# A change to a kernel

A Trainium2 kernel in Tile. Each change is traced through the code before it is run; then its result is given, and at the end why.

## The inputs

From the reference program:

~~~python
D_MODEL = 1024
BATCH = 1
SEQ = 256
DEPTH = 2
N_MIXERS = 2
N_POOL_LAYERS = (DEPTH + 1) // 2
N_DN_LAYERS = DEPTH // 2
RMS_EPS = 1e-6
POOL_WINDOWS = (2, 4, 8, 16)
POOL_GROUPS = len(POOL_WINDOWS)
POOL_GROUP_DIM = D_MODEL // POOL_GROUPS
DN_HEAD_DIM = 128
DN_HEADS = D_MODEL // DN_HEAD_DIM
DN_KEY_DIM = DN_HEADS * DN_HEAD_DIM
DN_CONV = 4
DN_CHUNK = 64
DN_IN_DIM = 4 * DN_KEY_DIM + 2 * DN_HEADS
DENSE_FF = 2816
N_EXPERTS = 8
TOP_K = 2
EXPERT_FF = 3584
DEPTH_2 = 1
MEM_LEN = 256
HD = 64
SB_HEADS = 8
FOX_HEADS = 8
MEM_HEADS = 4
MEM_HD = 128
D_SB = SB_HEADS * HD
D_FOX = FOX_HEADS * HD
D_MEM = MEM_HEADS * MEM_HD
N_BRANCH = 3
D_FF = 4 * D_MODEL
BLOCK_Q = 128
EPS = 1e-6
NEG_INF = -1e30
SPLITS = (D_SB, D_SB, D_SB, D_FOX, D_FOX, D_FOX, FOX_HEADS, D_MEM, N_BRANCH * D_MODEL)
D_IN = sum(SPLITS)
_drawn_inputs = setup_inputs
def setup_inputs(seed=0):
    out = dict(first_inputs(seed))
    for name, value in second_inputs(seed + 1).items():
        if name != "x":
            out[name + "_2"] = value
    return out
def setup_inputs(seed=0):
    import zlib
    import numpy as np
    out = dict(_drawn_inputs(seed))
    spreads = {}
    factors = {'g_mix_norm_2': 5.423,
     'g_mem_norm_2': 8.0,
     'g_fox_q_2': 8.0,
     'g_fox_k_2': 8.0,
     'g_mem_q_2': 8.0,
     'g_mem_k_2': 8.0,
     'g_mlp_norm_2': 9.36}
    for name, (base, spread) in spreads.items():
        noise = np.random.default_rng([zlib.crc32(name.encode()), seed]).standard_normal(out[name].shape)
        drawn = base * np.exp(spread * noise) if base else spread * noise
        out[name] = __import__('jax').numpy.asarray(drawn.astype(out[name].dtype))
    for name, factor in factors.items():
        out[name] = (out[name] * factor).astype(out[name].dtype)
    return out
~~~

## The kernel

This version passes the check below. Parts that the changes do not touch are left out, as marked.

~~~python
import math
from contextlib import ExitStack, contextmanager, nullcontext
import numpy as np
import concourse.bass as bass
import concourse.tile as tile
from concourse import mybir
# ... lines 7 to 12 stand in the diff
AX = mybir.AxisListType
PSUM = bass.MemoryType.PSUM
D = 1024
NT = 256
KD = D // 128
FF0 = 2816
FF1 = 4096
NE = 8
FE = 3584
FC = 896
RAW_D = 3072
RAW_M = 4608
FIRST_M = (1792, 1792)
SPARE_1 = []
# ... lines 27 to 33 stand in the diff
OFF_SBQ, OFF_SBK, OFF_SBV = 0, 512, 1024
OFF_FQ, OFF_FK, OFF_FV = 1536, 2048, 2560
OFF_FL, OFF_MQ, OFF_GT = 3072, 3080, 3592
def tblk(name, c0, k=KD, w=128):
    return (name, "t", c0, k, w)
def nrow(name, r0, c0, w, k=1):
    return (name, "n", r0, c0, w, k)
# ... lines 41 to 48 left out
def plan_first():
    u = [nrow("pool_w_in", k, 0, D) for k in range(KD)]
# ... lines 51 to 53 left out
    u += [tblk("dn_w_in", 4096, KD, 16)]
    for c0 in (0, 512):
        u += [nrow("w_mem_kv_2", k, c0, 512, 2) for k in range(0, KD, 2)]
# ... lines 57 to 62 left out
    u += [nrow("dn_w_out", k, 0, D) for k in range(KD)]
    return u
def plan_moe():
    u = []
    n = NE * 4
    for i in range(n + 1):
        if i < n:
            e, c = divmod(i, 4)
            for w in ("moe_w_gate", "moe_w_up"):
                u += [(w, "e", e, k, c * FC, FC) for k in range(KD)]
        if i:
            e, c = divmod(i - 1, 4)
            u += [("moe_w_down", "e", e, c * 7 + k, 0, D) for k in range(7)]
    return u
def plan_second():
    w = "w_in_2"
    u = [tblk(w, OFF_FL, KD, 8)]
    def nat(c0):
        return [nrow(w, j, c0, 512, 2) for j in range(0, KD, 2)]
# ... lines 82 to 95 left out
    u += [nrow("w_out_2", k, 0, D) for k in range(KD)]
# ... lines 97 to 108 left out
def pack_tiles(units, cap, first=()):
    tiles, cur, n = [], [], 0
    for u in units:
        c = unit_cols(u)
        if n + c > (first[len(tiles)] if len(tiles) < len(first) else cap):
            tiles.append((cur, n))
            cur, n = [], 0
        cur.append(u)
        n += c
    tiles.append((cur, n))
    return tiles
def lay_unit(inp, u):
    w = inp[u[0]][0]
    kind = u[1]
    if kind == "t":
        _, _, c0, k, n = u
        return w[:k * 128, c0:c0 + n].reshape(k, 128, n).transpose(1, 0, 2).reshape(128, k * n)
    if kind == "n":
        _, _, r0, c0, n, k = u
# ... lines 128 to 130 left out
    _, _, e, r, c0, n = u
    return w[e, r * 128:(r + 1) * 128, c0:c0 + n]
def lay_stream(inp, units, cap, first=()):
    tiles = pack_tiles(units, cap, first)
# ... lines 135 to 172 left out
def band_const():
# ... lines 174 to 176 left out
    for g, w in enumerate((2, 4, 8, 16)):
        cnt = np.minimum(t + 1, w)
        for sc in range(2):
            d = t - (s + sc * 128)
            out[:, g, sc] = ((d >= 0) & (d < w)) * 1.0 - (d == 0) * cnt
    return out.reshape(128, 2048)
def small_cols(inp):
# ... lines 184 to 192 left out
    parts["rw"] = inp["moe_router_w"][0].reshape(KD, 128, NE).transpose(1, 0, 2).reshape(128, KD * NE)
# ... lines 194 to 198 left out
def lay_inputs(inputs):
# ... lines 200 to 204 left out
    return {
# ... lines 206 to 208 left out
        "small": np.ascontiguousarray(np.concatenate([sm[n] for n, _ in SMALL_COLS], axis=1)),
        "cst": np.concatenate([v for v in const_cols().values()], axis=1),
# ... lines 211 to 216 left out
def cs(c):
    return slice(c * 128, (c + 1) * 128)
class Stream:
    def __init__(self, kb, units, src, cap, wsp, first=(), spare=()):
        self.kb, self.src, self.cap, self.wsp = kb, src, cap, wsp
        self.raw = None
        self.tiles = pack_tiles(units, cap, first)
        self.units = units
        self.where = []
        for i, (us, n) in enumerate(self.tiles):
            c = 0
            for u in us:
                self.where.append((i, c))
                c += unit_cols(u)
        self.offs = [0]
        for _, n in self.tiles:
            self.offs.append(self.offs[-1] + n)
# ... lines 234 to 237 left out
    def load(self, pieces=1):
# ... lines 239 to 242 left out
        r = self.raw.tile([128, self.cap], F32, name="raw")
        step = n // pieces
        for c in range(0, n, step):
            ap = bass.AP(tensor=self.src.tensor, offset=self.src.offset + self.offs[i] * 128 + c,
                         ap=[[n, 128], [1, step]])
            self.kb.nc.sync.dma_start(r[:, c:c + step], ap)
        self.loaded[i] = r
        self.next_load += 1
    def nxt(self, expect=None):
        nc = self.kb.nc
        u = self.units[self.i]
        assert expect is None or u[0] == expect, (u, expect)
        t, c = self.where[self.i]
        self.i += 1
        while self.next_load <= t:
            self.load()
        n = unit_cols(u)
        raw = self.loaded[t][:, c:c + n]
        hi = self.wsp.tile([128, 1024], F32R, name="whi")
        lo = self.wsp.tile([128, 1024], F32R, name="wlo")
        eng = nc.gpsimd if self.i in self.spare else nc.vector
        with self.kb.held():
            nc.scalar.copy(hi[:, :n], raw)
            eng.tensor_tensor(lo[:, :n], raw, hi[:, :n].bitcast(F32), op=OP.subtract)
        return hi, lo
class KB:
# ... lines 269 to 276 stand in the diff
    def setup(self, wsp):
        nc, I = self.nc, self.I
        enter, pool = self.ctx.enter_context, self.pool
        self.cp = enter(pool("consts"))
        self.hp = enter(pool("hres"))
        self.gp = enter(pool("gp"))
        self.sp = enter(pool("small", 2))
# ... lines 284 to 293 left out
        self.C = {}
# ... lines 295 to 298 left out
        m = sum(w for _, w in SMALL_COLS)
        st = self.cp.tile([128, m], F32, name="smallc")
# ... lines 301 to 304 left out
        self.st = Stream(self, plan_first(), I["w_first"], RAW_D, self.wsp, spare=SPARE_1)
# ... lines 306 to 315 left out
    def row(self, i):
        g = self.gp.tile([128, D], F32, name="grow", bufs=2)
# ... lines 318 to 320 left out
    def mm3(self, out, l, r, first, last):
        mm = self.nc.tensor.matmul
        mm(out, l[0], r[0], start=first, stop=False)
        mm(out, l[0], r[1], start=False, stop=False)
        mm(out, l[1], r[0], start=False, stop=last)
    def split_ps(self, hi, lo, ps):
        self.last_hi = self.nc.scalar.copy(hi, ps)
# ... lines 328 to 339 stand in the diff
    def held(self):
        if self.pins[2] <= 0:
            yield
            return
        self.pins[2] -= 1
        with self.tc.issue_after(self.pins[0].ins), self.tc.issue_after(self.pins[1].ins):
            yield
    @contextmanager
    def behind(self):
        with self.tc.issue_after(self.last_hi.ins), self.tc.issue_after(self.last_lo.ins):
            yield
    def guess(self, y, x):
        self.nc.vector.tensor_scalar(y.bitcast(I32), x.bitcast(I32), -0.5, float(0x5F3759DF), op0=OP.mult, op1=OP.add)
    def rsqrt(self, x, pool, cols, name="rq"):
        V = self.nc.vector
# ... lines 355 to 357 left out
        for _ in range(3):
            V.tensor_tensor(t, y, y, op=OP.mult)
            V.scalar_tensor_tensor(t, t, -0.5, x, op0=OP.mult, op1=OP.mult)
            V.scalar_tensor_tensor(y, t, 1.5, y, op0=OP.add, op1=OP.mult)
        return y
    def rsqrt1(self, x, name):
        V, pool = self.nc.vector, self.sp
        m = pool.tile([128, 1], F32, name=name + "m")
        t = pool.tile([128, 1], F32, name=name + "t")
        y = pool.tile([128, 1], F32, name=name)
        self.guess(y, x)
        V.tensor_scalar(m, x, -0.5, None, op0=OP.mult)
        for _ in range(3):
            V.scalar_tensor_tensor(t, y, m, y, op0=OP.mult, op1=OP.mult)
# ... lines 372 to 388 stand in the diff
        r = r or self.r
        xn = dst or pool.tile([128, 2, D], F32, name=name)
        hi = (tpool or pool).tile([128, KD, NT], F32R, name=tname + "h")
        lo = (tpool or pool).tile([128, KD, NT], F32R, name=tname + "l")
        for c in range(2):
          with self.soon((P0, P1)[c]):
            for q in range(2):
# ... lines 396 to 403 stand in the diff
                self.split_ps(hi[:, 4 * q:4 * q + 4, c * 128:(c + 1) * 128],
                              lo[:, 4 * q:4 * q + 4, c * 128:(c + 1) * 128], p)
        return xn, (hi, lo)
    def lin_t(self, st, xT, out, name, k=KD):
        w = st.nxt(name)
        for j in range(k):
            self.mm3(out, (w[0][:, j * 128:(j + 1) * 128], w[1][:, j * 128:(j + 1) * 128]),
                     (xT[0][:, j], xT[1][:, j]), j == 0, j == k - 1)
    def rows_acc(self, ws, xs, acc, first, last):
        for c in range(2):
            for i, (w, x) in enumerate(zip(ws, xs)):
                for n in range(2):
                    self.mm3(acc[c][n], (x[0][:, c * 128:(c + 1) * 128], x[1][:, c * 128:(c + 1) * 128]),
                             (w[0][:, n * 512:(n + 1) * 512], w[1][:, n * 512:(n + 1) * 512]),
                             first and i == 0, last and i == len(ws) - 1)
    def small_n(self, st, xT, name, n, pool, ps, tag="pt"):
        nc = self.nc
        w = st.nxt(name)
        p = ps.tile([128, NT], F32, name=tag)
        for k in range(KD):
            ks = slice(k * n, (k + 1) * n)
            self.mm3(p[:n], (w[0][:, ks], w[1][:, ks]), (xT[0][:, k], xT[1][:, k]), k == 0, k == KD - 1)
        t = pool.tile([n, NT], F32, name="sm%d" % n)
        nc.scalar.copy(t, p[:n])
        p = ps.tile([128, 2, n], F32, name=tag)
        for c in range(2):
            nc.tensor.transpose(p[:, c], t[:, cs(c)], self.C["ident"][:n, :n])
        return p
    def lin_n(self, st, xT, acc, name, k=KD, group=4):
        for j in range(0, k, group):
            ws = [st.nxt(name) for _ in range(group)]
            xs = [(xT[0][:, j + i], xT[1][:, j + i]) for i in range(group)]
            self.rows_acc(ws, xs, acc, j == 0, j + group == k)
# ... lines 437 to 449 stand in the diff
        with self.pool("pl", 1) as pl, self.pool("plps", 4, space=PSUM) as ps, \
                self.pool("placc", 1, space=PSUM) as pa:
            xn, xT = self.norm_t(self.h, self.g0, pl, ps)
            acc = self.acc_tiles(pa)
            self.lin_n(st, xT, acc, "pool_w_in")
            self.rest()
# ... lines 456 to 458 left out
            nc.scalar.copy(bandr, band)
            uh = pl.tile([128, 2, D], F32R, name="uh")
            ul = pl.tile([128, 2, D], F32R, name="ul")
            for c in range(2):
                for n in range(2):
                    s = slice(n * 512, (n + 1) * 512)
                    self.split_ps(uh[:, c, s], ul[:, c, s], acc[c][n])
            mh = pl.tile([128, KD, NT], F32R, name="mh", tag="xTh")
            ml = pl.tile([128, KD, NT], F32R, name="ml", tag="xTl")
            for b in range(0, KD, 2):
                p = ps.tile([128, 2, NT], F32, name="pt")
                for r in range(2):
                    ch = slice((b + r) * 128, (b + r + 1) * 128)
                    gi = b // 2
                    for i, (u, s) in enumerate(((uh, 0), (ul, 0), (uh, 1), (ul, 1))):
# ... lines 474 to 477 left out
            wg = [st.nxt("pool_w_group") for _ in range(4)]
            for c in range(2):
                for q in range(2):
                    p = ps.tile([128, 2, NT], F32, name="pt")
                    for r in range(2):
                        gi = 2 * q + r
                        for k in range(2):
                            self.mm3(p[:, r], (mh[:, 2 * gi + k, c * 128:(c + 1) * 128],
# ... lines 486 to 493 left out
                    hs = self.h[:, c, q * 512:(q + 1) * 512]
                    nc.vector.tensor_tensor(hs, y.rearrange("p a b -> p (a b)"), hs, op=OP.add)
                self.hsum(self.h, c)
    def ffn(self, st, row, pairs, up, down, gate=None, last=False, at=-1, extra=None):
        nc, tc = self.nc, self.tc
        with self.pool("ff", 1) as pl, self.pool("ffps", 4, space=PSUM) as ps, \
                self.pool("ffacc", 1, space=PSUM) as pa:
            sq = self.last_sq
            _, xT = self.norm_t(self.h, self.row(row), pl, ps)
            if gate:
                self.hold(sq, self.last_xn, 2)
            acc = self.acc_tiles(pa)
            prev = None
            def block(name):
                p = ps.tile([128, 2, NT], F32, name="pt")
                for r in range(2):
                    self.lin_t(st, xT, p[:, r], name)
                return p
            for i in range(pairs + 1):
                cur = None
                if i == at:
                    with self.behind():
                        extra(ps)
                if i < pairs:
                    t = pl.tile([128, 2, NT], F32, name="hid", bufs=2)
                    if gate:
                        pg = block(gate)
                        nc.scalar.activation(t, pg, AF.Silu)
# ... lines 522 to 531 left out
                if prev:
                    ws = [st.nxt(down) for _ in range(2)]
                    self.rows_acc(ws, [(prev[0][:, r], prev[1][:, r]) for r in range(2)], acc, i == 1, i == pairs)
# ... lines 535 to 539 left out
            for c in range(2):
                for n in range(2):
                    sl = slice(n * 512, (n + 1) * 512)
                    nc.vector.tensor_tensor(self.h[:, c, sl], acc[c][n], self.h[:, c, sl], op=OP.add)
                    (nc.sync, nc.scalar)[n].dma_start(o[:, c, sl], self.h[:, c, sl])
    def deltanet(self, st):
        tc = self.tc
        with self.pool("dn", 1) as pl, self.pool("dnps", 2, space=PSUM) as pa, \
                self.pool("dnpm", 1, space=PSUM) as pm:
            with self.pool("dnx", 1) as px:
                _, xT = self.norm_t(self.h, self.row(2), px, pa, tpool=pl)
# ... lines 551 to 556 left out
        nc, C = self.nc, self.C
        mm = nc.tensor.matmul
        V = nc.vector
# ... lines 560 to 565 left out
        nc.scalar.activation(e, e, AF.Exp, scale=-1.0)
        V.tensor_scalar(e, e, 1.0, None, op0=OP.add)
# ... lines 568 to 584 left out
        V.tensor_tensor(ekd, p, gc, op=OP.subtract)
        nc.scalar.activation(ekd, ekd, AF.Exp)
        return beta, gd, gc, ngc, egc, ekd
    def dn_core(self, st, xT, dec, pl, wk, pa, pm):
        nc, C = self.nc, self.C
        mm = nc.tensor.matmul
        V = nc.vector
        beta, gd, gc, ngc, egc, ekd = dec
        def proj(part, hp):
            ps = pa.tile([128, 2, NT], F32, name="pt")
# ... lines 595 to 664 left out
        for hp in range(4):
            o, z = outs[hp]
            p = pa.tile([128, 4, 128], F32, name="pt")
# ... lines 668 to 672 left out
            ws = [st.nxt("dn_w_out") for _ in range(2)]
# ... lines 674 to 677 left out
        nc, V = self.nc, self.nc.vector
# ... lines 679 to 682 left out
        nc.scalar.activation(e, e, AF.Exp, scale=-1.0)
        V.tensor_scalar(u, e, 1.0, None, op0=OP.add)
        V.tensor_scalar(d, u, -1.0, None, op0=OP.add)
        V.tensor_tensor(d, e, d, op=OP.subtract)
        nc.scalar.activation(e, u, AF.Ln)
        V.reciprocal(u, u)
        V.tensor_tensor(d, d, u, op=OP.mult)
        V.tensor_tensor(e, e, d, op=OP.add)
        V.scalar_tensor_tensor(out, x, 0.0, e, op0=OP.max, op1=OP.add)
    def dn_solve(self, hp, qT, kT, wk, pm, beta, dt):
        nc, C = self.nc, self.C
        mm, V = nc.tensor.matmul, nc.vector
# ... lines 695 to 699 left out
        for i, (r, c) in enumerate(CH):
            mm(p[:, i], kT[:, r, cs(c)], kT[:, r, cs(c)], start=True, stop=True)
        N = wk.tile([128, 4, 128], F32, name="nmat", bufs=2)
        for i, (r, c) in enumerate(CH):
# ... lines 704 to 706 left out
        for i, (r, c) in enumerate(CH):
            mm(p[:, i], kT[:, r, cs(c)], qT[:, r, cs(c)], start=True, stop=True)
        QK = wk.tile([128, 4, 128], F32, name="qkd", bufs=4)
        V.tensor_tensor(QK, p, dt, op=OP.mult)
# ... lines 711 to 714 left out
        for s, Q in self.lev.items():
# ... lines 716 to 722 left out
            nc.scalar.copy(packed(T), even(p))
# ... lines 724 to 730 left out
            r = slice(0, Q.shape[2])
# ... lines 732 to 735 left out
    def dn_out(self, hp, prep, vT, wk, pm, beta, egc):
        nc, C = self.nc, self.C
        mm, V = nc.tensor.matmul, nc.vector
# ... lines 739 to 742 left out
        for i, (r, c) in enumerate(CH):
            nc.tensor.transpose(p[:, i], vT[:, r, cs(c)], C["ident"])
        v = wk.tile([128, 4, 128], F32, name="vnat", bufs=1)
        nc.scalar.copy(v, p)
# ... lines 747 to 750 left out
        for r in range(2):
            h = 2 * hp + r
            nc.scalar.activation(vn[:, 2 * r], p[:, r], AF.Copy, scale=beta[:, 0, h:h + 1])
# ... lines 754 to 757 left out
        nc.scalar.copy(S, p[:, :2])
        p = bank()
        for r in range(2):
            mm(p[:, r], kT[:, r, cs(1)], S[:, r], start=True, stop=True)
        for r in range(2):
            mm(p[:, 2 + r], qT[:, r, cs(1)], S[:, r], start=True, stop=True)
        qs = wk.tile([128, 4, 128], F32, name="qstate", tag="nmat", bufs=2)
        for r in range(2):
            h = 2 * hp + r
            nc.scalar.activation(qs[:, r], p[:, r], AF.Copy, scale=egc[:, 1, h:h + 1])
            nc.scalar.activation(qs[:, 2 + r], p[:, 2 + r], AF.Copy, scale=egc[:, 1, h:h + 1])
# ... lines 769 to 772 left out
        for r in range(2):
            h = 2 * hp + r
            nc.scalar.activation(vn[:, 2 * r + 1], p[:, r], AF.Copy, scale=beta[:, 1, h:h + 1])
# ... lines 776 to 779 left out
        for r in range(2):
            nc.scalar.copy(o[:, 2 * r], p[:, 2 * r])
            V.tensor_tensor(o[:, 2 * r + 1], p[:, 2 * r + 1], qs[:, 2 + r], op=OP.add)
        s = wk.tile([128, 4], F32, name="oss")
        for i in range(4):
            j = wk.tile([128, 128], F32, name="ojunk")
            nc.scalar.activation(j, o[:, i], AF.Square, accum_out=s[:, i:i + 1])
        V.tensor_scalar(s, s, 1.0 / 128, EPS, op0=OP.mult, op1=OP.add)
        rs = self.rsqrt(s, wk, 4, "l2r")
        V.tensor_tensor(o, o, rs[:, :, None].to_broadcast([128, 4, 128]), op=OP.mult)
        return o
    def route(self, pl, rp, ps):
        nc, tc, C, V = self.nc, self.tc, self.C, self.nc.vector
# ... lines 793 to 812 stand in the diff
            V.scalar_tensor_tensor(lg[:, c], p, self.r[c], C["rb"], op0=OP.mult, op1=OP.add)
            V.tensor_scalar(self.hn[:, c], hg[:, c], self.r[c], None, op0=OP.mult)
        rank = rp.tile([128, 2, NE], F32, name="rank")
        gt = rp.tile([128, 2, NE, NE], F32, name="gt")
        eq = rp.tile([128, 2, NE, NE], F32, name="eq")
        lb = lg[:, :, None, :].to_broadcast([128, 2, NE, NE])
        l1 = lg[:, :, :, None].to_broadcast([128, 2, NE, NE])
        V.tensor_tensor(gt, lb, l1, op=OP.is_gt)
        V.tensor_tensor(eq, lb, l1, op=OP.is_equal)
        V.tensor_tensor(eq, eq, C["lt8"].rearrange("p (a b) -> p a b", a=NE)[:, None].to_broadcast([128, 2, NE, NE]),
                        op=OP.mult)
# ... lines 824 to 851 stand in the diff
        m = self.I["mem"].rearrange("(c p) d -> p c d", p=128)
        r = {}
        for c in range(2):
            nc.sync.dma_start(mem[:, c], m[:, c])
            self.hsum(mem, c, r=r)
        _, self.mT = self.norm_t(mem, self.row(6), rp, ps, dst=mem, tname="mT", r=r)
        self.rp = rp
    def memory(self, st, pa, pm):
        nc, C = self.nc, self.C
        acc = [pm.tile([128, 512], F32, name="pn", bufs=2) for _ in range(2)]
        self.heads(self.nat512(st, self.mT, "w_mem_kv_2", acc), 4, C["mkg"], self.mk, self.rp, pa)
# ... lines 863 to 875 stand in the diff
            for j in range(4):
                for c in range(2):
                    mm(p[:, j], self.hn[:, c, (4 * q + j) * 128:(4 * q + j + 1) * 128], oh[:, c],
                       start=c == 0, stop=c == 1)
            self.split_ps(xg[0][:, 4 * q:4 * q + 4], xg[1][:, 4 * q:4 * q + 4], p)
        p = pt.tile([128, 260], F32, name="pt")
        for c in range(2):
            nc.tensor.transpose(p[:, c * 128:(c + 1) * 128], oh[:, c], C["ident"])
        for c in range(2):
            mm(p[:, 256:257], oh[:, c], self.gates[:, c, e:e + 1], start=c == 0, stop=c == 1)
        oht = wk.tile([128, 2, 128], F32R, name="oht")
        nc.scalar.copy(oht, p[:, :256].rearrange("p (c t) -> p c t", c=2))
        gs = wk.tile([128, 1], F32, name="gslot")
        nc.scalar.copy(gs, p[:, 256:257])
        return xg, oht, gs
    def experts(self, pl):
        with self.pool("mow", 2) as wk, self.pool("mogu", 4, space=PSUM) as pg, \
                self.pool("most", 2, space=PSUM) as pt, self.pool("mody", 2, space=PSUM) as pd:
            self.expert_loop(wk, pg, pt, pd)
    def expert_loop(self, wk, pg, pt, pd):
# ... lines 896 to 901 stand in the diff
        def half(name, xg, k, w, p, last):
            for s in range(2):
                self.mm3(p[s][:, :448], (xg[0][:, k], xg[1][:, k]),
                         (w[0][:, s * 448:(s + 1) * 448], w[1][:, s * 448:(s + 1) * 448]), k == 0, k == KD - 1)
        for i in range(n + 1):
            cur = None
            if i < n:
# ... lines 909 to 911 left out
                for part, name in enumerate(("moe_w_gate", "moe_w_up")):
                    p = [pg.tile([128, 512], F32, name="gu") for _ in range(2)]
                    for k in range(KD):
                        half(name, xg, k, st.nxt(name), p, False)
                    for s in range(2):
                        hs = hid[:, s * 448:(s + 1) * 448]
                        if part == 0:
                            nc.scalar.activation(hs, p[s][:, :448], AF.Silu)
                        else:
                            V.tensor_tensor(hs, p[s][:, :448], hs, op=OP.mult)
                hT = (wk.tile([128, 7, 128], F32R, name="hTh"), wk.tile([128, 7, 128], F32R, name="hTl"))
                for j0, j1 in ((0, 4), (4, 7)):
                    p = pt.tile([128, 4, 128], F32, name="pt")
                    for j in range(j0, j1):
                        nc.tensor.transpose(p[:, j - j0], hid[:, j * 128:(j + 1) * 128], C["ident"])
                    self.split_ps(hT[0][:, j0:j1], hT[1][:, j0:j1], p[:, :j1 - j0])
                cur = (e, c, hT)
                if c == 1 and e + 1 < NE:
                    lists[e + 1] = self.gather(e + 1, wk, pt)
            if prev:
# ... lines 932 to 949 stand in the diff
                            p = pt.tile([128, 512], F32, name="pt")
                            nc.tensor.matmul(p, oht[:, t], yh, start=True, stop=False)
                            nc.tensor.matmul(p, oht[:, t], yl, start=False, stop=True)
                            hs = self.h[:, t, s * 512:(s + 1) * 512]
                            V.tensor_tensor(hs, p, hs, op=OP.add)
                    if e == 4:
                        self.rare(pg, pt, pd)
            prev = cur
    def block2(self, st):
        nc, V = self.nc, self.nc.vector
        with self.pool("b2", 1) as pl, self.pool("b2ps", 3, space=PSUM) as pa, \
                self.pool("b2pm", 1, space=PSUM) as pm:
            with self.pool("b2x", 1) as px:
                xT = self.entry(px, pl, pa)
            with self.pool("b2w", 2) as wk:
                self.mix(st, xT, pl, wk, pa, pm)
    def entry(self, px, pl, ps):
# ... lines 967 to 986 stand in the diff
                V.tensor_scalar(self.h[:, c], hg[:, c], self.rsqrt1(r1[c], "r%d" % c), None, op0=OP.mult)
        return xT
    def pair_t(self, st, xT, name, pa, k=KD):
        p = pa.tile([128, 2, NT], F32, name="pt")
        for r in range(2):
            self.lin_t(st, xT, p[:, r], name, k)
        return p
    def nat512(self, st, xT, name, acc):
        for k in range(0, KD, 2):
            w = st.nxt(name)
            for c in range(2):
                cs = slice(c * 128, (c + 1) * 128)
                for r in range(2):
                    self.mm3(acc[c], (xT[0][:, k + r, cs], xT[1][:, k + r, cs]),
                             (w[0][:, r * 512:(r + 1) * 512], w[1][:, r * 512:(r + 1) * 512]),
                             k + r == 0, k + r == KD - 1)
        return acc
    def heads(self, ps2, n, gain, out, wk, ps, tag="pt", bufs=None):
        nc, V = self.nc, self.nc.vector
        w = 512 // n
        for c in range(2):
            sq = wk.tile([128, 512], F32, name="hsq", tag="e2")
            nc.scalar.activation(sq, ps2[c], AF.Square)
            s = wk.tile([128, n], F32, name="hs%d" % n)
            V.tensor_reduce(s, sq.rearrange("p (h d) -> p h d", h=n), axis=AX.X, op=OP.add)
            V.tensor_scalar(s, s, 1.0 / w, EPS, op0=OP.mult, op1=OP.add)
            r = self.rsqrt(s, wk, n, "hr%d" % n)
            V.tensor_tensor(sq.rearrange("p (h d) -> p h d", h=n), ps2[c].rearrange("p (h d) -> p h d", h=n),
                            r[:, :, None].to_broadcast([128, n, w]), op=OP.mult)
            p = ps.tile([128, 4, 128], F32, name=tag, bufs=bufs)
            for j in range(4):
                nc.tensor.transpose(p[:, j], sq[:, j * 128:(j + 1) * 128], self.C["ident"])
            nc.scalar.activation(out[:, :, cs(c)], p, AF.Copy, scale=gain)
    def mix(self, st, xT, pl, wk, pa, pm):
        nc, C, V = self.nc, self.C, self.nc.vector
        mm = nc.tensor.matmul
        mk, mv = self.mk, self.mv
        p = self.small_n(st, xT, "w_in_2", 8, pl, pm, tag="po")
        fl = pl.tile([128, 2, 8], F32, name="fl")
        V.tensor_tensor(fl, p, C["bf"][:, None, :].to_broadcast([128, 2, 8]), op=OP.add)
# ... lines 1027 to 1032 left out
        mm(p[:, 1], C["ones"], lf[:, 0], start=False, stop=True)
        nF = pl.tile([128, 2, 8], F32, name="nF")
        nc.scalar.copy(nF, p)
        def nat(t):
            for c, p in enumerate(self.nat512(st, xT, "w_in_2",
                                              [pa.tile([128, 512], F32, name="pt") for _ in range(2)])):
                nc.scalar.copy(t[:, c], p)
# ... lines 1040 to 1042 left out
        raw = pl.tile([128, 2, 2, 512], F32, name="fqk", tag="merged")
        def branch(i, o, name):
            for b in range(0, KD, 2):
                p = self.pair_t(st, xT, "w_in_2", pa)
                t = wk.tile([128, 2, NT], F32, name="gate")
                ins = nc.scalar.activation(t, p, AF.Sigmoid)
                with self.tc.issue_after(ins.ins):
                    nc.scalar.preload_act_table_set(LN_EXP)
                p = self.pair_t(st, o, name, pa, 4)
                m = merged[:, b:b + 2]
                V.tensor_tensor(t if i else m, p, t, op=OP.mult)
                if i:
                    V.tensor_tensor(m, m, t, op=OP.add)
# ... lines 1056 to 1059 left out
        for b in range(4):
            p = self.pair_t(st, xT, "w_in_2", pa)
            nc.scalar.activation(q[:, b], p[:, 0], AF.Copy, scale=0.125)
            nc.scalar.copy(k[:, b], p[:, 1])
# ... lines 1064 to 1077 left out
        self.heads(nat(pl.tile([128, 2, 512], F32, name="mqn", tag="v2", bufs=2)), 4, C["mqg"], mq, wk, pm, tag="pr", bufs=2)
# ... lines 1079 to 1081 left out
        merged = pl.tile([128, KD, NT], F32, name="merged")
# ... lines 1083 to 1087 left out
        for g in range(2):
# ... lines 1089 to 1091 left out
            ws = [st.nxt("w_out_2") for _ in range(4)]
# ... lines 1093 to 1096 left out
    def stick(self, hb, q, k, v, o, wk, pm):
        nc, C, V = self.nc, self.C, self.nc.vector
        mm = nc.tensor.matmul
        po = pm.tile([128, NT], F32, name="po")
        for r in range(2):
# ... lines 1102 to 1111 left out
            sp = wk.tile([128, 384], F32, name="sbs", tag="s2")
            V.scalar_tensor_tensor(sp, z, 0.0, e, op0=OP.max, op1=OP.add)
            d = sp.rearrange("p (a t) -> p a t", a=3)[:, 0:3:2]
            V.tensor_tensor(d, d, C["tris"][:, None, :].to_broadcast([128, 2, 128]), op=OP.mult)
# ... lines 1116 to 1127 left out
    def fox(self, hb, q, k, v, lf, nF, o, wk, pm):
        nc, C, V = self.nc, self.C, self.nc.vector
        mm = nc.tensor.matmul
        po = pm.tile([128, NT], F32, name="po")
        for r in range(2):
# ... lines 1133 to 1161 left out
            pt = wk.tile([128, 384], F32, name="fxp", tag="s2")
# ... lines 1163 to 1166 left out
    def mematt(self, hh, mq, mk, mv, o, wk, pm):
        nc, C, V = self.nc, self.C, self.nc.vector
        mm = nc.tensor.matmul
# ... lines 1170 to 1175 left out
        V.tensor_reduce(m, pz, axis=AX.X, op=OP.max)
# ... lines 1177 to 1187 left out
        pt = wk.tile([128, 2, NT], F32, name="mmp", tag="s2")
        nc.scalar.copy(pt, pT)
        po = pm.tile([128, NT], F32, name="po")
        for s in range(2):
            mm(po, mv[:, s, hh * 128:(hh + 1) * 128], pt[:, s], start=s == 0, stop=s == 1)
        self.put_o(o, hh, po, wk)
    def rare(self, pg, pt, pd):
        t = self.stm.where[self.stm.i][0]
        while self.stm.next_load < min(t + 4, len(self.stm.tiles)):
            self.stm.load()
        most = self.nc.values_load(self.cnti[0:1, 0:1], min_val=0, max_val=NT)
        with self.tc.If(most > 128):
            self.overflow(pg, pt, pd)
    def overflow(self, pg, pt, pd):
        nc, C, V = self.nc, self.C, self.nc.vector
        mm = nc.tensor.matmul
        sm = self.stm
        index = {u: i for i, u in enumerate(sm.units)}
# ... lines 1206 to 1212 left out
        misc, xg, hid, hT, y = [self.wsp.tile([128, 1024], F32, name="wlo") for _ in range(5)]
        pos = misc[:, 0:2 * NE].rearrange("p (c e) -> p c e", c=2)
        oh = misc[:, 128:384].rearrange("p (c t) -> p c t", c=2)
        oht = misc[:, 512:769]
        V.tensor_scalar(pos, self.pos[:, 0:2], -128.0, None, op0=OP.add)
        for e in range(NE):
            for c in range(2):
                V.tensor_scalar(oh[:, c], C["iota"], pos[:, c, e:e + 1], self.sel[:, c, e:e + 1],
                                op0=OP.is_equal, op1=OP.mult)
            for q in range(2):
                p = pt.tile([128, 512], F32, name="pt")
                for j in range(4):
                    for c in range(2):
                        mm(p[:, j * 128:(j + 1) * 128], self.hn[:, c, (4 * q + j) * 128:(4 * q + j + 1) * 128],
                           oh[:, c], start=c == 0, stop=c == 1)
                nc.scalar.copy(xg[:, q * 512:(q + 1) * 512], p)
            p = pt.tile([128, 260], F32, name="pt")
            for c in range(2):
                nc.tensor.transpose(p[:, c * 128:(c + 1) * 128], oh[:, c], C["ident"])
            for c in range(2):
                mm(p[:, 256:257], oh[:, c], self.gates[:, c, e:e + 1], start=c == 0, stop=c == 1)
            nc.scalar.copy(oht, p[:, :257])
            acc = [pd.tile([128, 512], F32, name="dacc") for _ in range(2)]
            for c in range(4):
                for part, name in enumerate(("moe_w_gate", "moe_w_up")):
                    p = [pg.tile([128, 512], F32, name="gu") for _ in range(2)]
                    for k in range(KD):
                        w = unit((name, "e", e, k, c * FC, FC))
                        for s in range(2):
                            mm(p[s][:, :448], xg[:, k * 128:(k + 1) * 128], w[:, s * 448:(s + 1) * 448],
                               start=k == 0, stop=k == KD - 1)
                    for s in range(2):
                        hs = hid[:, s * 448:(s + 1) * 448]
                        if part == 0:
                            nc.scalar.activation(hs, p[s][:, :448], AF.Silu)
                        else:
                            V.tensor_tensor(hs, p[s][:, :448], hs, op=OP.mult)
                for j0, j1 in ((0, 4), (4, 7)):
                    p = pt.tile([128, 512], F32, name="pt")
# ... lines 1252 to 1254 left out
                    nc.scalar.copy(hT[:, j0 * 128:j1 * 128], p[:, :(j1 - j0) * 128])
                for k in range(7):
                    w = unit(("moe_w_down", "e", e, c * 7 + k, 0, D))
                    for s in range(2):
                        mm(acc[s], hT[:, k * 128:(k + 1) * 128], w[:, s * 512:(s + 1) * 512],
                           start=c == 0 and k == 0, stop=c == 3 and k == 6)
            for s in range(2):
                ys = y[:, s * 512:(s + 1) * 512]
                nc.scalar.activation(ys, acc[s], AF.Copy, scale=oht[:, 256:257])
                for t in range(2):
                    p = pt.tile([128, 512], F32, name="pt")
                    mm(p, oht[:, t * 128:(t + 1) * 128], ys, start=True, stop=True)
                    hs = self.h[:, t, s * 512:(s + 1) * 512]
                    V.tensor_tensor(hs, p, hs, op=OP.add)
@with_exitstack
def build(ctx, tc, I, out):
    kb = KB(ctx, tc, I, out)
    kb.setup(5)
    raws = ExitStack()
    kb.st.raw = raws.enter_context(kb.pool("rawa", 3, side="right"))
    kb.start()
    kb.pool_layer(kb.st)
    with kb.pool("mkv") as mkp:
        kb.mk = mkp.tile([128, 4, NT], F32, name="mk")
        kb.mv = mkp.tile([128, 2, 512], F32, name="mv")
        kb.mems = ExitStack()
        rp = kb.mems.enter_context(kb.pool("mem", side="right"))
        kb.ffn(kb.st, 1, 11, "ffn_w_up", "ffn_w_down", gate="ffn_w_gate", at=6,
               extra=lambda ps: kb.mem_norm(rp, ps))
        kb.deltanet(kb.st)
        with kb.pool("moe") as pl:
            with kb.pool("rt") as rp, kb.pool("rtps", 4, space=PSUM) as ps:
                kb.route(pl, rp, ps)
            kb.gf, kb.gm = kb.row(4), kb.row(7)
            raws.close()
            kb.stm.raw = raws.enter_context(kb.pool("rawm", 4, side="right"))
            kb.experts(pl)
            raws.close()
        kb.st2.raw = raws.enter_context(kb.pool("rawb", 3, side="right"))
        kb.block2(kb.st2)
    kb.ffn(kb.st2, 8, 16, "w_ff_up_2", "w_ff_down_2", last=True)
    raws.close()
_OUT = (1, NT, D)
def kernel(**inputs):
    import concourse.bacc as _bacc
    from concourse.bass_utils import run_bass_kernel_spmd as _run
    nc = _bacc.Bacc("TRN2", target_bir_lowering=False, num_devices=1)
# ... lines 1302 to 1310 left out
~~~

## The check

Each version is built for the chip and then run in the instruction-level simulator with its race detector on. The run must end, and the outputs must be finite and agree with the reference within bounds. A version can fail by a data race, a semaphore race, a deadlock, NaN or inf, wrong values, a read of memory that it has not written, or a refusal by the build. The simulator fills memory that was never written with NaN and refuses most reads of bytes that still belong to an earlier tile. Tile gives a tile its slot at its first write; tiles of one tag take their slots in the order in which the code first writes them, while other ready work may be reordered; a deadlock over slots is found when the kernel is built.

## Change 1, to the kernel above

~~~diff
--- before.py
+++ after.py
@@ -7,6 +7,7 @@
 from concourse._compat import with_exitstack
 F32 = mybir.dt.float32
 F32R = mybir.dt.float32r
+BF16 = mybir.dt.bfloat16
 I32 = mybir.dt.int32
 AF = mybir.ActivationFunctionType
 OP = mybir.AluOpType
@@ -27,7 +28,6 @@
 SPARE_2 = list(range(2, 6)) + list(range(85, 91))
 LN_EXP = "natural_log_exp_and_others"
 EPS = 1e-6
-RQ = 1
 P0, P1, A0, A1 = 1000, 1000, 1000, 1000
 NEG = -1.0e30
 HD = 64
@@ -269,8 +269,7 @@
     def __init__(self, ctx, tc, I, out):
         self.ctx, self.tc, self.I, self.out = ctx, tc, I, out
         self.nc = tc.nc
-        self.r = {}
-        self.late = None
+        self.r, self.sts, self.sqs = {}, {}, {}
         self.pins = [None, None, 0]
     def pool(self, name, bufs=1, **kw):
         return self.tc.tile_pool(name=name, bufs=bufs, reuse_waits="tile", **kw)
@@ -328,12 +327,11 @@
         self.last_lo = self.nc.vector.tensor_tensor(lo, ps, hi.bitcast(F32), op=OP.subtract)
     def hold(self, act, dve, units):
         self.pins = [act, dve, units]
-    def first(self, ins):
-        if self.late is not None:
-            self.tc.add_manual_dep(self.late.ins, ins.ins.name,
+    def first(self, ins, others):
+        for o in others:
+            self.tc.add_manual_dep(o.ins, ins.ins.name,
                                    mybir.DependencyInfo(mybir.DependencyClass.NoSync, mybir.DependencyReason.DATA),
-                                   reason="the first chunk's norm comes first")
-            self.late = None
+                                   reason="order of the chain")
     def soon(self, n):
         return self.tc.high_priority(offset=n) if n else nullcontext()
     @contextmanager
@@ -372,17 +370,18 @@
             V.scalar_tensor_tensor(y, t, 1.5, y, op0=OP.add, op1=OP.mult)
         return y
     def sumsq(self, x, c, name="ss"):
-        nc = self.nc
         s = self.sp.tile([128, 2], F32, name=name)
         for i in range(2):
-            j = self.gp.tile([128, 512], F32, name="junk")
-            self.last_sq = nc.scalar.activation(j, x[:, c, i * 512:(i + 1) * 512], AF.Square, scale=1.0 / 32,
-                                                accum_out=s[:, i:i + 1])
+            self.sqs[c, i] = self.square(x[:, c, i * 512:(i + 1) * 512], s[:, i:i + 1])
         return s
+    def square(self, x, out):
+        j = self.gp.tile([128, 512], F32, name="junk")
+        self.last_sq = self.nc.scalar.activation(j, x, AF.Square, scale=1.0 / 32, accum_out=out)
+        return self.last_sq
     def hsum(self, x, c, r=None):
         s = self.sumsq(x, c)
         t = self.sp.tile([128, 1], F32, name="st")
-        self.nc.vector.scalar_tensor_tensor(t, s[:, 0:1], EPS, s[:, 1:2], op0=OP.add, op1=OP.add)
+        self.sts[c] = self.nc.vector.scalar_tensor_tensor(t, s[:, 0:1], EPS, s[:, 1:2], op0=OP.add, op1=OP.add)
         (self.r if r is None else r)[c] = self.rsqrt1(t, "r%d" % c)
     def norm_t(self, h, g, pool, ps, dst=None, name="xn", tname="xT", tag="pt", r=None, tpool=None):
         nc = self.nc
@@ -396,8 +395,6 @@
                 sl = slice(q * 512, (q + 1) * 512)
                 self.last_xn = nc.vector.scalar_tensor_tensor(xn[:, c, sl], h[:, c, sl], r[c], g[:, sl],
                                                               op0=OP.mult, op1=OP.mult)
-                if c == 0 and q == 1:
-                    self.first(self.last_xn)
                 p = ps.tile([128, 4, 128], F32, name=tag)
                 for j in range(4):
                     nc.tensor.transpose(p[:, j], xn[:, c, (4 * q + j) * 128:(4 * q + j + 1) * 128], self.C["ident"])
@@ -437,13 +434,14 @@
     def acc_tiles(self, ps):
         return [[ps.tile([128, 512], F32, name="acc%d%d" % (c, n)) for n in range(2)] for c in range(2)]
     def add_acc(self, acc):
+        self.late = []
         for c in range(2):
             with self.soon((A0, A1)[c]):
                 for n in range(2):
                     s = self.h[:, c, n * 512:(n + 1) * 512]
                     ins = self.nc.vector.tensor_tensor(s, acc[c][n], s, op=OP.add)
-                    if n == 0:
-                        self.late = ins if c else None
+                    if c:
+                        self.late.append(ins)
                 self.hsum(self.h, c)
     def pool_layer(self, st):
         nc, tc, I = self.nc, self.tc, self.I
@@ -793,20 +791,30 @@
         st = self.st
         mm = nc.tensor.matmul
         g = self.row(3)
+        trisb = rp.tile([128, 128], BF16, name="trisb")
+        onesb = rp.tile([128, 128], BF16, name="onesb")
+        nc.gpsimd.tensor_copy(trisb, C["tris"])
+        nc.gpsimd.tensor_copy(onesb, C["ones"])
+        hT = rp.tile([128, KD, NT], F32, name="hgT")
         hg = rp.tile([128, 2, D], F32, name="hg")
-        hT = rp.tile([128, KD, NT], F32, name="hgT")
         self.hn = pl.tile([128, 2, D], F32, name="hn")
-        lg = rp.tile([128, 2, NE], F32, name="lg")
+        lg = pl.tile([128, 2, NE], F32, name="lg")
         for c in range(2):
             for q in range(2):
                 sl = slice(q * 512, (q + 1) * 512)
                 ins = V.tensor_tensor(hg[:, c, sl], self.h[:, c, sl], g[:, sl], op=OP.mult)
-                if q == RQ:
-                    self.first(ins)
+                if c == 0 and q == 1:
+                    self.first(ins, self.late + [self.sts[0]])
                 p = ps.tile([128, 4, 128], F32, name="pt")
                 for j in range(4):
                     nc.tensor.transpose(p[:, j], hg[:, c, (4 * q + j) * 128:(4 * q + j + 1) * 128], C["ident"])
-                nc.scalar.copy(hT[:, 4 * q:4 * q + 4, cs(c)], p)
+                copied = nc.scalar.copy(hT[:, 4 * q:4 * q + 4, cs(c)], p)
+            if c == 0:
+                self.first(copied, [self.sqs[1, 0], self.sqs[1, 1]])
+            else:
+                with tc.issue_after(copied.ins):
+                    nc.scalar.preload_act_table_set(LN_EXP)
+                self.hold(copied, ins, 5)
             p = ps.tile([128, NE], F32, name="pt")
             for k in range(KD):
                 mm(p, hT[:, k, cs(c)], C["rw"][:, k * NE:(k + 1) * NE], start=k == 0, stop=k == KD - 1)
@@ -824,28 +832,30 @@
         V.tensor_tensor(gt, gt, eq, op=OP.add)
         V.tensor_reduce(rank, gt, axis=AX.X, op=OP.add)
         self.sel = pl.tile([128, 2, NE], F32, name="sel")
+        selb = rp.tile([128, 2, NE], BF16, name="selb")
+        V.tensor_scalar(selb, rank, 2.0, None, op0=OP.is_lt)
+        p = ps.tile([128, 3, NE], F32, name="pt")
+        mm(p[:, 0], trisb, selb[:, 0], start=True, stop=True)
+        mm(p[:, 1], trisb, selb[:, 1], start=True, stop=False)
+        mm(p[:, 1], onesb, selb[:, 0], start=False, stop=True)
+        mm(p[:, 2], onesb, selb[:, 0], start=True, stop=False)
+        mm(p[:, 2], onesb, selb[:, 1], start=False, stop=True)
+        self.pos = pl.tile([128, 3, NE], F32, name="pos")
+        V.tensor_copy(self.pos, p)
         V.tensor_scalar(self.sel, rank, 2.0, None, op0=OP.is_lt)
         m = rp.tile([128, 2], F32, name="mx")
         V.tensor_reduce(m, lg, axis=AX.X, op=OP.max)
         V.tensor_tensor(lg, lg, m[:, :, None].to_broadcast([128, 2, NE]), op=OP.subtract)
         nc.scalar.activation(lg, lg, AF.Exp)
+        self.gates = pl.tile([128, 2, NE], F32, name="gates")
+        self.weigh = lg, pl.tile([128, 2], F32, name="sg")
+    def gate(self):
+        V = self.nc.vector
+        lg, m = self.weigh
         V.tensor_tensor(lg, lg, self.sel, op=OP.mult)
         V.tensor_reduce(m, lg, axis=AX.X, op=OP.add)
         V.reciprocal(m, m)
-        self.gates = pl.tile([128, 2, NE], F32, name="gates")
         V.tensor_tensor(self.gates, lg, m[:, :, None].to_broadcast([128, 2, NE]), op=OP.mult)
-        p = ps.tile([128, 3, NE], F32, name="pt")
-        mm(p[:, 0], C["tris"], self.sel[:, 0], start=True, stop=True)
-        mm(p[:, 1], C["tris"], self.sel[:, 1], start=True, stop=False)
-        mm(p[:, 1], C["ones"], self.sel[:, 0], start=False, stop=True)
-        mm(p[:, 2], C["ones"], self.sel[:, 0], start=True, stop=False)
-        mm(p[:, 2], C["ones"], self.sel[:, 1], start=False, stop=True)
-        self.pos = pl.tile([128, 3, NE], F32, name="pos")
-        nc.scalar.copy(self.pos, p)
-        cnt = pl.tile([128, 1], F32, name="cntf")
-        V.tensor_reduce(cnt, self.pos[:, 2], axis=AX.X, op=OP.max)
-        self.cnti = pl.tile([128, 1], I32, name="cnti")
-        V.tensor_copy(self.cnti, cnt)
     def mem_norm(self, rp, ps):
         nc = self.nc
         mem = rp.tile([128, 2, D], F32, name="mem")
@@ -863,13 +873,16 @@
         acc = [pm.tile([128, 512], F32, name="pm%d" % i) for i in range(2)]
         for c, p in enumerate(self.nat512(st, self.mT, "w_mem_kv_2", acc)):
             nc.scalar.copy(self.mv[:, c], p)
-    def gather(self, e, wk, pt, base=0.0):
+    def gather(self, e, wk, pt):
         nc, C, V = self.nc, self.C, self.nc.vector
         mm = nc.tensor.matmul
         oh = wk.tile([128, 2, 128], F32, name="oh")
         for c in range(2):
-            V.tensor_scalar(oh[:, c], C["iota"], self.pos[:, c, e:e + 1], self.sel[:, c, e:e + 1],
-                            op0=OP.is_equal, op1=OP.mult)
+            ins = V.tensor_scalar(oh[:, c], C["iota"], self.pos[:, c, e:e + 1], self.sel[:, c, e:e + 1],
+                                  op0=OP.is_equal, op1=OP.mult)
+        if e == 0:
+            with self.tc.issue_after(ins.ins):
+                self.gate()
         xg = (wk.tile([128, KD, 128], F32R, name="xgh"), wk.tile([128, KD, 128], F32R, name="xgl"))
         for q in range(2):
             p = pt.tile([128, 4, 128], F32, name="pt")
@@ -896,6 +909,11 @@
         nc, C, V = self.nc, self.C, self.nc.vector
         st = self.stm
         lists = {0: self.gather(0, wk, pt)}
+        cnt = wk.tile([128, 1], F32, name="cntf", bufs=1)
+        self.cnti = wk.tile([128, 1], I32, name="cnti", bufs=1)
+        with self.behind():
+            V.tensor_reduce(cnt, self.pos[:, 2], axis=AX.X, op=OP.max)
+            V.tensor_copy(self.cnti, cnt)
         accs = {}
         prev = None
         n = NE * 4
@@ -932,18 +950,22 @@
                 e, c, hT = prev
                 if c == 0:
                     accs[e] = [pd.tile([128, 512], F32, name="dacc") for _ in range(2)]
-                for k in range(7):
-                    w = st.nxt("moe_w_down")
+                k = 0
+                while k < 7:
+                    m = 4 if e == NE - 1 and c == 3 and k == 3 else 1
+                    ws = [st.nxt("moe_w_down") for _ in range(m)]
                     for s in range(2):
-                        self.mm3(accs[e][s], (hT[0][:, k], hT[1][:, k]),
-                                 (w[0][:, s * 512:(s + 1) * 512], w[1][:, s * 512:(s + 1) * 512]),
-                                 c == 0 and k == 0, c == 3 and k == 6)
+                        for j, w in enumerate(ws):
+                            self.mm3(accs[e][s], (hT[0][:, k + j], hT[1][:, k + j]),
+                                     (w[0][:, s * 512:(s + 1) * 512], w[1][:, s * 512:(s + 1) * 512]),
+                                     c == 0 and k == 0, c == 3 and k + j == 6)
+                    k += m
                 if c == 3:
                     _, oht, gs = lists.pop(e)
                     acc = accs.pop(e)
                     for s in range(2):
-                        yh = wk.tile([128, 512], F32R, name="yh", bufs=1)
-                        yl = wk.tile([128, 512], F32R, name="yl", bufs=1)
+                        yh = wk.tile([128, 512], F32R, name="yh")
+                        yl = wk.tile([128, 512], F32R, name="yl")
                         nc.scalar.activation(yh, acc[s], AF.Copy, scale=gs)
                         V.scalar_tensor_tensor(yl, acc[s], gs, yh.bitcast(F32), op0=OP.mult, op1=OP.subtract)
                         for t in range(2):
@@ -967,20 +989,26 @@
         nc, V = self.nc, self.nc.vector
         hg = px.tile([128, 2, D], F32, name="hg")
         r1, r2 = {}, {}
-        for c in range(2):
-            for q in range(2):
-                sl = slice(q * 512, (q + 1) * 512)
-                V.tensor_tensor(hg[:, c, sl], self.h[:, c, sl], self.gf[:, sl], op=OP.mult)
-            s1 = self.sumsq(self.h, c)
+        ss = [[self.sp.tile([128, 2], F32, name=n) for n in ("ss", "ss2")] for _ in range(2)]
+        for q in range(2):
+            sl = slice(q * 512, (q + 1) * 512)
+            for c in range(2):
+                self.square(self.h[:, c, sl], ss[c][0][:, q:q + 1])
+                ins = V.tensor_tensor(hg[:, c, sl], self.h[:, c, sl], self.gf[:, sl], op=OP.mult)
+                if q == 1 and c == 0:
+                    self.first(ins, self.late)
+                sq = self.square(hg[:, c, sl], ss[c][1][:, q:q + 1])
+        for c in range(2):
+            s1, s2 = ss[c]
             t1 = self.sp.tile([128, 1], F32, name="st")
             V.scalar_tensor_tensor(t1, s1[:, 0:1], EPS, s1[:, 1:2], op0=OP.add, op1=OP.add)
-            s2 = self.sumsq(hg, c, "ss2")
             t2 = self.sp.tile([128, 1], F32, name="st2")
             V.scalar_tensor_tensor(t2, t1, EPS, s2[:, 0:1], op0=OP.mult, op1=OP.add)
             V.tensor_tensor(t2, t2, s2[:, 1:2], op=OP.add)
             r2[c] = self.rsqrt1(t2, "rr%d" % c)
             r1[c] = t1
         _, xT = self.norm_t(hg, self.gm, px, ps, r=r2, tpool=pl)
+        self.hold(sq, self.last_xn, 5)
         with self.behind():
             nc.scalar.preload_act_table_set(LN_EXP)
             for c in range(2):
~~~

### Trace

**1. Hunks in order.**
- `BF16` is added and `RQ` goes. `self.late = None` is replaced by `self.r, self.sts, self.sqs = {}, {}, {}`.
- `first(ins, others)` adds one manual edge per entry of `others`, and no longer clears `self.late`.
- `sumsq` is split into `sumsq` and `square`; squares go into `sqs` and the small sum into `sts`.
- `norm_t` no longer calls `first`. `add_acc` collects both chunk 1 adds in the list `self.late`.
- `route`: bf16 `trisb`, `onesb`, `selb`; `lg` moves to `pl`; new order edges, a table preload and a hold; positions come before the gates; `gate()` is split off.
- `gather` runs `gate()` at e == 0. `cntf` and `cnti` move into the expert pool `wk`.
- Down projection: the last four units are grouped; `yh` and `yl` go from one buffer to two.
- `entry`: squares and products interleave, with `self.first(ins, self.late)` and a new hold.

**2. Direction of the manual edge.** The call is `self.tc.add_manual_dep(o.ins, ins.ins.name, ...)`. Which side waits? The removed version used the same argument order, with the late add as first argument and the reason "the first chunk's norm comes first". The add stands earlier in the code, and the edge only serves that reason if the add waits for the norm product. The method name `first(ins)` says the same. So each `o` issues after `ins`.

**3. Edges in route.** At c = 0, q = 1: `self.first(ins, self.late + [self.sts[0]])`. `ins` is hg[:,0,512:1024] = h[:,0,512:1024] times g. It needs the chunk 0 add and row 3, but neither chunk 1 adds nor r[0]. `self.late` holds two chunk 1 adds from the latest `add_acc`. deltanet's own closing lines are left out, so that add_acc is either deltanet's or the earlier ffn's. If it were the ffn's, deltanet's h would come after those adds and the cycle would already close here; the route's use of `sts[0]` fits deltanet ending in `add_acc`, which is assumed. Then the adds need only acc and h chunk 1. `sts[0]` needs chunk 0 squares, which do not feed `ins`. No cycle.

**4. The copy edge.** `self.first(copied, [self.sqs[1, 0], self.sqs[1, 1]])`: squares of chunk 1 wait for the ScalarE copy of hT at c = 0, q = 1. That copy needs transposes of hg[:,0] into the second `pt` bank. Could that bank still belong to deltanet's acc? Its release needs at most the chunk 1 adds, and these wait only for `ins`, not for the bank. The squares come after. The `junk` slot is used in written order by earlier squares only. The chain ends without a loop.

**5. bf16 positions.** `selb` holds 0 or 1. The Trainium skill's page on TensorE has accumulation in fp32 in PSUM, so counts up to 256 are exact given 0/1 constants. Both operands of each matmul are bf16. p is one bank holding 3 × 8 columns. Group p[:,0] starts and stops, then p[:,1] starts, stops, then p[:,2]. They run one after another, so a later start clears only bits, not finished data. `V.tensor_copy(self.pos, p)` reads PSUM with VectorE, which is legal. The GpSimd copies of tris and ones are SBUF to SBUF, legal as well. Values hold.

**6. Gates.** `lg` now lives in `pl` ("moe"), which outlives "rt", and `sg` too. `self.sel` is written in route before `gate()` reads it. In `gather(0)`, `gate()` is traced before `mm(p[:, 256:257], oh[:, c], self.gates...)`, so the read follows the write. `issue_after(ins.ins)` points at the second one-hot, which needs no gates. Closed.

**7. cnti.** It is allocated in `wk` with bufs=1, written from `pos[:, 2]` before the loop, and read by `values_load` in `rare` at e == 4, inside `experts`. `wk` is still open. `behind()` uses the last splits of gather(0), which are older instructions.

**8. Down loop.** For e = 7, c = 3: k = 0, 1, 2 singly, then m = 4 covers k + j = 3..6, and k becomes 7. Four `whi`/`wlo` tiles are alive and setup passes 5. Stop falls at k + j == 6 for each s. Other chunks run 7 single steps. Start is c == 0 and k == 0 only; the m = 4 case has c = 3, so no double start. The extra yh/yl slots cost 2 × 2 KiB per partition; the total cannot be formed from printed lines.

**9. entry's small tiles.** `ss` and `ss2` each have two tiles in a pool of bufs 2; both are written by squares (accum_out) before t1 and t2 read them. t1 is kept in r1 for both chunks; `st` has two slots. Fine.

**10. entry's order edge.** At q = 1, c = 0: `self.first(ins, self.late)`. What does `self.late` hold here? It is assigned only in `add_acc` (`self.late = []`, then append). Between route and entry come `experts`, `rare` and `block2`. The expert adds are printed as `V.tensor_tensor(hs, p, hs, op=OP.add)` with no record kept. `first` no longer clears anything. So `self.late` is still the pair used in route, the chunk 1 adds that feed route's h.

**11. Following that edge.** By step 2 those old adds must issue after entry's product `hg[:, 0, 512:1024]`. That product reads `self.h[:, 0, 512:1024]`, last written by the add of expert 7 (t = 0, s = 1). That add needs p, from yh, from acc, from hT, from xg, from `self.hn[:, c]` for both c, and from oh, which needs `pos`, from `selb`. `hn[:, 1]` comes from route's `hg[:, 1]`, which reads `self.h[:, 1]`, written by the very adds in `self.late`. So add → entry product → expert add → gather → hn[:, 1] → add. The data dependencies are true read-after-write ones, so no schedule meets them.

**12. Does something break the loop?** In the passing version `first` set `self.late = None` after one use and entry had no call, so no edge of this kind existed. The `tc.If` in `rare` lies between the two ends; it orders its own body as a unit and gives the old adds no way to wait on a later product. How the builder treats such an edge across the block is not shown, a small doubt: it might ignore it or refuse it.

**13. Holds.** `self.hold(sq, self.last_xn, 5)` in entry pins five later weight splits behind norm_t instructions that do not use those weights. It adds no loop of its own.

**14. Weighing.** Bf16 counting, moved gates, grouped down units and route's edges all close. The stale `self.late` in `entry` forms a cycle of one backward order edge and true data dependencies, present on every schedule and met when the build schedules. The forecast is a deadlock found at build, with some weight left for the edge being dropped or refused across the If.

Verdict before the run: it deadlocks (chance of passing: 14 in 100).

### Result

The version deadlocked.

~~~text
DeadlockException: Deadlock detected!
Tile grow_5214 (needed by I-5215, InstDMACopy from kernel.py::318) is waiting for a slot of tag 'grow' (without tag= or offset=, a tile's tag is its name) of pool 'gp' (bufs=2); all of that tag's slots are held by grow_5123, grow_5212.
Tile raw_5431 (needed by I-5432, InstDMACopy from kernel.py::248) is waiting for a slot of tag 'raw' (without tag= or offset=, a tile's tag is its name) of pool 'rawm' (bufs=4); all of that tag's slots are held by raw_5279, raw_5301, raw_5323, raw_5379.
If the tiles on a line above must be live at the same time, raise bufs= for their tag or give some of them another tag.
  line 1335, in kernel: with tile.TileContext(nc) as tc:
~~~

## Trying a fix

Steps 10 and 11: held `grow_5123` is likely `row(3)`, kept by unfinished route products; `grow_5214` is `row(7)`. `raw_5431` waits behind the stalled experts. `entry` needs current late adds, so `expert_loop` must record its final chunk 1 add, preserving the intended order.

~~~diff
--- before.py
+++ after.py
@@ -974,5 +974,7 @@
                             nc.tensor.matmul(p, oht[:, t], yl, start=False, stop=True)
                             hs = self.h[:, t, s * 512:(s + 1) * 512]
-                            V.tensor_tensor(hs, p, hs, op=OP.add)
+                            ins = V.tensor_tensor(hs, p, hs, op=OP.add)
+                            if s and t:
+                                self.late = [ins]
                     if e == 4:
                         self.rare(pg, pt, pd)
~~~

At `entry`, `self.late` now holds only expert 7's add for s = 1, t = 1. The product it waits for reads chunk 0, ready after the t = 0 add. The last `p` reuses the slot of s = 0, t = 1, so no slot loop appears. No tile is added. Remaining risks are an overlap of `hg` with expert memory and a hidden fault in route or the left-out deltanet lines; both look smaller than the removed cycle. Chance of passing: 85 in 100.

The patched version passed the check.

The run confirms that the patched version builds and passes the check; it was not run on a chip. The patch cures the fault: the edge in `entry` stays, and its saved instruction is current. It gives up no part of the change. Only the add for `s` = 1, `t` = 1 is recorded, so the add for `s` = 0, `t` = 1 gets no such edge. The forecast's `hg` overlap caused no failure. That `grow_5123` is `row(3)` rests partly on left-out lines.

## Why change 1 failed

The deciding rule is that data dependencies and manual edges together must form no cycle; it follows from the code, while the message names only the stuck slots. Before the change, the old `first` set `self.late = None` after one use. Route's call cleared it, so the call inside `norm_t` found nothing to order when `entry` ran.

On a chip. The build stops while the instructions are being ordered, so no program exists and nothing reaches a chip.

The trace in hindsight. The forecast was right. Steps 10 and 11 decided it, resting on step 2's inference of edge direction and step 3's admitted assumption that deltanet's left-out lines end in `add_acc`. Step 12 is false in "entry had no call": the old `norm_t`, which entry calls, ran `self.first(self.last_xn)`. Step 13 is false in "behind norm_t instructions": one pin is `sq`, entry's own square of `hg`; only `self.last_xn` comes from `norm_t`. The result settles step 12's doubt: the build ended in a deadlock, and neither dropped the edge nor refused it. The trace did not foresee the slot tags `grow` and `raw` that the message would print. The patched version passed with only the recorded add changed, which bears out that the stale list was the fault.

To carry over. When a helper that adds manual order edges stops clearing its saved instructions, find at each new call which instructions the variable still holds, and check that the instruction they must follow does not depend on them through data, slot waits or other order edges.
